# A change to a kernel

A Trainium2 kernel in Tile. Each change is traced through the code before it is run; then its result is given, and at the end why.

## The inputs

From the reference program:

~~~python
D_MODEL = 1024
BATCH = 1
SEQ = 2048
DEPTH = 1
N_META = 16
BLOCK = 128
WINDOW = 128
HEAD_DIM = 64
ATT_Q_HEADS = D_MODEL // HEAD_DIM
ATT_KV_HEADS = max(ATT_Q_HEADS // 8, 1)
ATT_GROUP = ATT_Q_HEADS // ATT_KV_HEADS
ATT_WIDTH = ATT_Q_HEADS * HEAD_DIM
ATT_KV_WIDTH = ATT_KV_HEADS * HEAD_DIM
ROPE_THETA = 10000.0
RWKV_HEAD = 64
RWKV_HEADS = D_MODEL // RWKV_HEAD
RWKV_WIDTH = RWKV_HEADS * RWKV_HEAD
DECAY_LORA = 64
ICLR_LORA = 64
RWKV_SHIFT_WIDTH = 3 * RWKV_WIDTH + DECAY_LORA + ICLR_LORA
RMS_EPS = 1e-6
GN_EPS = 64e-5
NEG_INF = -1e30
SPLIT_SIZES = (ATT_WIDTH, ATT_KV_WIDTH, ATT_KV_WIDTH, ATT_WIDTH, RWKV_WIDTH, RWKV_WIDTH, RWKV_WIDTH, DECAY_LORA, ICLR_LORA, RWKV_WIDTH, D_MODEL, D_MODEL)
IN_WIDTH = 2 * ATT_WIDTH + 2 * ATT_KV_WIDTH + 4 * RWKV_WIDTH + DECAY_LORA + ICLR_LORA + 2 * D_MODEL
kernel_name = 'hybrid_swa_sink_rwkv7_gated_merge'
_drawn_inputs = setup_inputs
def setup_inputs(seed: int = 0) -> dict:
    key = jax.random.key(seed)
    ks = jax.random.split(key, 20)
    f32 = jnp.float32
    def nrm(k, shape, s):
        return jax.random.normal(k, shape, f32) * s
    L = DEPTH
    return {
        'x': nrm(ks[0], (BATCH, SEQ, D_MODEL), 1.0),
        'meta_tokens': nrm(ks[1], (N_META, D_MODEL), 1.0),
        'norm_w': 1.0 + nrm(ks[2], (L, D_MODEL), 0.05),
        'w_in': nrm(ks[3], (L, D_MODEL, IN_WIDTH), D_MODEL ** -0.5),
        'att_sinks': nrm(ks[4], (L, ATT_Q_HEADS), 1.0),
        'rk_mu': jax.random.uniform(ks[5], (L, RWKV_SHIFT_WIDTH), f32, 0.0, 1.0),
        'rk_w0': jax.random.uniform(ks[6], (L, RWKV_WIDTH), f32, -6.0, -1.0),
        'rk_w2': nrm(ks[7], (L, DECAY_LORA, RWKV_WIDTH), 0.1),
        'rk_a0': nrm(ks[8], (L, RWKV_WIDTH), 0.5),
        'rk_a2': nrm(ks[9], (L, ICLR_LORA, RWKV_WIDTH), 0.5 * ICLR_LORA ** -0.5),
        'rk_k_k': 0.85 + nrm(ks[10], (L, RWKV_WIDTH), 0.05),
        'rk_k_a': 1.0 + nrm(ks[11], (L, RWKV_WIDTH), 0.05),
        'rk_r_k': nrm(ks[12], (L, RWKV_HEADS, RWKV_HEAD), 0.1),
        'rk_ln_w': 1.0 + nrm(ks[13], (L, RWKV_WIDTH), 0.05),
        'rk_ln_b': nrm(ks[14], (L, RWKV_WIDTH), 0.01),
        'w_branch_att': nrm(ks[15], (L, ATT_WIDTH, D_MODEL), ATT_WIDTH ** -0.5),
        'w_branch_rwkv': nrm(ks[16], (L, RWKV_WIDTH, D_MODEL), RWKV_WIDTH ** -0.5),
        'w_out': nrm(ks[17], (L, D_MODEL, D_MODEL), D_MODEL ** -0.5),
        'final_norm_w': 1.0 + nrm(ks[18], (D_MODEL,), 0.05),
    }
def setup_inputs(seed=0):
    import zlib
    import numpy as np
    out = dict(_drawn_inputs(seed))
    spreads = {}
    factors = {'att_sinks': 37.835,
     'rk_w2': 4.74,
     'rk_k_k': 10.205,
     'rk_k_a': 3.175,
     'rk_ln_w': 3.577,
     'rk_ln_b': 27.452}
    for name, (base, spread) in spreads.items():
        noise = np.random.default_rng([zlib.crc32(name.encode()), seed]).standard_normal(out[name].shape)
        drawn = base * np.exp(spread * noise) if base else spread * noise
        out[name] = __import__('jax').numpy.asarray(drawn.astype(out[name].dtype))
    for name, factor in factors.items():
        out[name] = (out[name] * factor).astype(out[name].dtype)
    return out
~~~

## The kernel

This version passes the check below. Parts that the changes do not touch are left out, as marked.

~~~python
import math
from contextlib import ExitStack
import numpy as np
import concourse.bass as bass
import concourse.tile as tile
from concourse import mybir
from concourse._compat import with_exitstack
F32 = mybir.dt.float32
F32R = mybir.dt.float32r
F16 = mybir.dt.float16
BF16 = mybir.dt.bfloat16
I32 = mybir.dt.int32
AF = mybir.ActivationFunctionType
ALU = mybir.AluOpType
AX = mybir.AxisListType
PSUM = bass.MemoryType.PSUM
DRAM = bass.MemoryType.DRAM
P = 128
D = 1024
KT = D // P
SEQ = 2048
META = 16
T = SEQ + META
NH = 16
C = 64
CAP = 5 * C
GC = 9
COL = {}
# ... lines 29 to 33 left out
DECAY = math.exp(-0.5)
RSQRT_MAGIC = 1597463007.0
EXPONENT = 0x7F800000
W3 = {"k": "k", "r": "r", "v": "v", "lo": "v"}
PR = {"mu_r": 0, "mu_k": 8, "mu_v": 16, "mu_lo": 24, "w0": 32, "a0": 40, "k_k": 48, "k_a": 56, "r_k": 64,
      "ln_w": 72, "ln_b": 80}
NPR = 88
class K:
    def __init__(self, tc, ins, scratch):
        self.tc, self.nc = tc, tc.nc
        self.i = ins
        self.s = scratch
        self.pin = True
    def mm(self, *a, **k):
        r = self.nc.tensor.matmul(*a, **k)
        return self.tc.keep_in_program_order(r) if self.pin else r
    def tr(self, *a):
        r = self.nc.tensor.transpose(*a)
        return self.tc.keep_in_program_order(r) if self.pin else r
    def constants(self, ctx):
        nc, tc, i = self.nc, self.tc, self.i
        c = ctx.enter_context(tc.tile_pool(name="const", bufs=1))
        self.cpool = c
        def ones(shape, name):
            t = c.tile(shape, F32, name=name, tag=name)
            nc.gpsimd.memset(t, 1.0)
            return t
        def keep(t, pattern, base, mult, op, fill=0.0):
            nc.gpsimd.affine_select(out=t, in_=t, pattern=pattern, compare_op=op, fill=fill, base=base,
                                    channel_multiplier=mult)
        self.ident = ones([P, P], "ident")
        keep(self.ident, [[-1, P]], 0, 1, ALU.is_equal)
        self.two = ones([P, 2], "two")
        nc.gpsimd.memset(self.two[0:64, 1:2], 0.0)
        nc.gpsimd.memset(self.two[64:128, 0:1], 0.0)
        self.mA = ones([P, P], "mA")
        for r0 in (0, 64):
            keep(self.mA[r0:r0 + 64, 0:64], [[1, 64]], -1, -1, ALU.is_ge)
            keep(self.mA[r0:r0 + 64, 64:128], [[1, 64]], 0, -1, ALU.is_ge)
        self.one_row = ones([1, P], "one_row")
        self.scan1 = c.tile([P, CAP], BF16, name="scan1", tag="scan1")
        nc.gpsimd.memset(self.scan1, 1.0)
        nc.gpsimd.memset(self.scan1.rearrange("p (c t) -> p c t", t=C)[:, :, 0:1], 0.0)
        self.eps = c.tile([P, 1], F32, name="eps", tag="eps")
        nc.gpsimd.memset(self.eps, 1e-6)
    def params(self):
        nc, tc, i, c = self.nc, self.tc, self.i, self.cpool
        with tc.tile_pool(name="par", bufs=1, side="right") as pool, tc.tile_pool(name="par_ps", bufs=1, space=PSUM, side="right") as pp:
            rows = pool.tile([P, P], F32, name="rows")
# ... lines 83 to 88 left out
            pt = pp.tile([P, P], F32, name="pt")
            self.tr(pt, rows, self.ident)
            self.par = c.tile([P, NPR], F32, name="par", tag="par")
            nc.vector.tensor_copy(self.par, pt[:, :NPR])
        self.mu2 = c.tile([P, 25, 2], F32, name="mu2", tag="mu2")
        nc.vector.tensor_copy(self.mu2[:, :, 0], self.par[:, 0:25])
        nc.vector.tensor_scalar(self.mu2[:, :, 1], self.par[:, 0:25], -1.0, 1.0, op0=ALU.mult, op1=ALU.add)
        self.hp = c.tile([P, 32], F32, name="hp", tag="hp")
# ... lines 97 to 99 left out
    def pcol(self, name, p):
        return self.par[:, PR[name] + p:PR[name] + p + 1]
    def fetch(self, key):
        nc = self.nc
        name, p = key
        c0 = COL[name] + p * P
        if name in W3:
            raw = self.w3pool.tile([P, KT, P], F32, name="wraw", tag="wraw", bufs=2)
        else:
            raw = self.wpool.tile([P, KT, P], F32, name="wraw", tag="wraw", bufs=1)
        nc.sync.dma_start(raw, self.i["w_in"][0, :, c0:c0 + P].rearrange("(k p) c -> p k c", p=P))
        self.wraw[key] = raw, None, None
    def measure(self, key):
# ... lines 113 to 116 left out
        sc = self.wpool.tile([P, 8], F32, name="wsc", tag="wsc", bufs=8)
# ... lines 118 to 121 left out
        row = self.wdr.tile([1, P], F32, name="wm", tag="wm")
        all_ = self.wpool.tile([P, P], F32, name="wall", tag="wall", bufs=2)
# ... lines 124 to 126 left out
    def ready(self, key):
# ... lines 128 to 142 left out
        hi = pool.tile([P, KT, P], F16, name="whi", tag="whi" + tag)
        lo = pool.tile([P, KT, P], F16, name="wlo", tag="wlo" + tag)
# ... lines 145 to 152 left out
    def w_in(self, name, p):
        key = name, p
        if key not in self.wready:
            self.ready(key)
        return self.wready.pop(key)
    def proj(self, out, w, c0, c1):
        hi, lo = w[:2]
        n = 0
        for k in range(KT):
            for a, b in ((hi, self.uh), (hi, self.ul), (lo, self.uh)):
                self.mm(out, lhsT=a[:, k], rhs=b[:, k, c0:c1], start=(n == 0), stop=(n == 3 * KT - 1))
                n += 1
            if k < KT - 1:
                yield c1 - c0
    def u_scale(self, ctx):
        nc, tc, i = self.nc, self.tc, self.i
        pool = ctx.enter_context(tc.tile_pool(name="u", bufs=1))
        self.uh = pool.tile([P, KT, 2 + T], F16, name="uh", tag="uh")
        self.ul = pool.tile([P, KT, 2 + T], F16, name="ul", tag="ul")
        self.ud = pool.tile([P, 1], F32, name="ud", tag="ud")
        self.hd = {n: self.cpool.tile([P, 8], F32, name="hd", tag="hd" + n) for n in ("ga", "gr")}
    def make_u(self):
        nc, tc, i = self.nc, self.tc, self.i
        p1, p2, ps = self.u1, self.u2, self.ups
        nw = p1.tile([P, D], F32, name="nw")
        nc.sync.dma_start(nw, i["norm_w"].to_broadcast((P, D)))
        sc = p1.tile([P, 4], F32, name="usc")
# ... lines 180 to 190 left out
        def turn(x, n, c0):
            for g in range(2):
                pt = ps.tile([P, 4, P], F32, name="pt", tag="pt")
                for k in range(4):
                    kk = 4 * g + k
                    self.tr(pt[:, k, :n], x[:n, kk * P:(kk + 1) * P], self.ident[:n, :n])
                h = self.uh[:, 4 * g:4 * g + 4, c0:c0 + n]
                nc.scalar.activation(h, pt[:, :, :n], AF.Copy, scale=us)
                nc.vector.scalar_tensor_tensor(self.ul[:, 4 * g:4 * g + 4, c0:c0 + n], pt[:, :, :n], us, h, op0=ALU.mult,
                                               op1=ALU.subtract)
        ahead = []
        for src, n, c0 in jobs:
            x = p2.tile([P, D], F32, name="x", tag="x", bufs=6)
            nc.sync.dma_start(x[:n], src)
            sq = p2.tile([P, D], F32, name="sq", tag="sq")
            ss = p2.tile([P, 1], F32, name="ss", tag="ss", bufs=4)
# ... lines 207 to 217 left out
    def mus(self, w, idx, pool):
        t = pool.tile([P, 2], F32, name="mus", tag="mus", bufs=8)
        self.nc.vector.tensor_scalar(t, self.mu2[:, idx, :], w[2], None, op0=ALU.mult)
        return t
    def mix(self, z, pz, n, pad, mu):
        nc = self.nc
        if pad:
            nc.gpsimd.memset(z[:, 0:pad], 0.0)
        nc.scalar.activation(z[:, pad:pad + n], pz[:, 2:2 + n], AF.Identity, scale=mu[:, 1:2])
        nc.vector.scalar_tensor_tensor(z[:, pad:pad + n], pz[:, 1:1 + n], mu[:, 0:1], z[:, pad:pad + n], op0=ALU.mult,
                                       op1=ALU.add)
    def span(self, c, n):
        if c == 0:
            return 0, META + (n - 1) * C, C - META
        return META + (c - 1) * C, META + (c + n - 1) * C, 0
    def first(self, pairs, fills, outer):
# ... lines 234 to 238 left out
        with ExitStack() as ctx:
            self.wpool = ctx.enter_context(tc.tile_pool(name="w", bufs=2))
            self.wdr = ctx.enter_context(tc.tile_pool(name="wd", bufs=4, space=DRAM))
            right = ctx.enter_context(ExitStack())
            self.p3 = right.enter_context(tc.tile_pool(name="r3", bufs=2, side="right"))
            self.w3pool = right.enter_context(tc.tile_pool(name="w3", bufs=1, side="right"))
            lo = self.lo = self.p3.tile([P, (T + C - META)], F32, name="lo", tag="lo", bufs=1)
            with ExitStack() as c2:
                self.u1 = c2.enter_context(tc.tile_pool(name="u1", bufs=1))
                self.u2 = c2.enter_context(tc.tile_pool(name="u2", bufs=2))
                self.ups = c2.enter_context(tc.tile_pool(name="ups", bufs=3, space=PSUM))
                pq = c2.enter_context(tc.tile_pool(name="uq", bufs=3, space=PSUM))
# ... lines 251 to 258 left out
                def project(nm, c, n):
                    if nm not in w:
                        w[nm] = self.w_in(nm, 0)
                    pz = pq.tile([P, 512], F32, name="pz", tag="pz")
# ... lines 263 to 266 left out
                    else:
                        yield from self.proj(pz[:, :n - c], w[nm], 2 + c, 2 + n)
                        t = self.u2.tile([P, 512], F32, name="t", tag="t")
# ... lines 270 to 302 left out
            self.p2 = ctx.enter_context(tc.tile_pool(name="r2", bufs=2))
            self.dr = ctx.enter_context(tc.tile_pool(name="rd", bufs=2, space=DRAM))
            self.pq = ctx.enter_context(tc.tile_pool(name="rq", bufs=2, space=PSUM))
            self.px = ctx.enter_context(tc.tile_pool(name="rx", bufs=1, space=PSUM))
            self.pa = right.enter_context(tc.tile_pool(name="ra", bufs=3, space=PSUM, side="right"))
# ... lines 308 to 319 left out
            for s in range(len(todo) + 1):
# ... lines 321 to 336 left out
                else:
                    p, gi = todo[s]
                    g = {"p": p, "gi": gi, "chunks": groups[gi], "g0": groups[gi][0][0],
                         "gn": sum(n for _, n in groups[gi]), "z": z}
                    nxt = todo[s + 1][0] if gi == n4 - 1 and s + 1 < len(todo) else None
                    tracks.append((self.prepare(g), [1, 1] + [1] * 16, 0.0, 0.45))
                    tracks.append((self.inverse(g), [8] + [1] * 32, 0.45, 1.0))
                    upto = (total - 3) * (s + 1) // len(todo) if s + 1 < len(todo) else total
                    if gi == 0:
                        upto = max(upto, 4 * (queue.index(("gr", p)) + 1))
# ... lines 347 to 361 left out
    def units(self, n):
        for _ in range(n):
            next(self.br)
            yield 768
    def mixed(self, steps, n, proj, nxt, w3, z, soon):
        self.w3next = w3
        a = max(n - 1, (n + 1) // 2)
# ... lines 369 to 395 left out
        at = 0
# ... lines 397 to 406 left out
    def w3(self, p):
        r = {}
        for n, (nm, mun) in enumerate((("k", "mu_k"), ("r", "mu_r"), ("v", "mu_v"))):
            w = self.w_in(nm, p)
            r[nm] = w, self.mus(w, PR[mun] + p, self.wpool)
        return r
    def projections(self, p, grp, w3, z):
        for c, n in grp:
            a, b, pad = self.span(c, n)
            for nm in "krv":
                w, mu = w3[nm]
                pz = self.pq.tile([P, 512], F32, name="pz", tag="pz")
                yield from self.proj(pz[:, :b - a + 2], w, a, b + 2)
                zt = self.p3.tile([P, CAP], F32, name="z" + nm, tag="z" + nm, bufs=3)
                self.mix(zt, pz, b - a, pad, mu)
                z[nm, p, c] = zt
                yield b - a + 2
    def fill_steps(self, tiles):
        nc = self.nc
        for n, (nm, m) in enumerate(tiles):
            w = self.w_in(nm, m)
            d, hd = w[2:]
            for s in range(4):
# ... lines 430 to 433 left out
                pz = self.pq.tile([P, 512], F32, name="pz", tag="pz")
                yield from self.proj(pz, w, c0, c0 + 512)
                t = self.wpool.tile([P, 512], F32, name="ft", tag="ft")
# ... lines 437 to 444 left out
    def prepare(self, g):
        nc, tc, i, p2, px = self.nc, self.tc, self.i, self.p2, self.px
        p, g0, gn, z, lo = g["p"], g["g0"], g["gn"], g["z"], self.lo
        if g["gi"] == 0:
            lw = self.lw = self.p3.tile([P, P], F32, name="lw", tag="lw")
            nc.sync.dma_start(lw[0:64], i["rk_w2"][0, :, p * P:(p + 1) * P])
            nc.sync.dma_start(lw[64:128], i["rk_a2"][0, :, p * P:(p + 1) * P])
            S = self.S[p] = p2.tile([P, P], F32, name="S", tag="S")
            nc.gpsimd.memset(S, 0.0)
        lw = self.lw
        AR = g["AR"] = p2.tile([P, GC, 2, C], F32, name="AR", tag="AR")
        Am = g["Am"] = p2.tile([P, GC, 2, P], F32, name="Am", tag="Am")
        BT = g["BT"] = p2.tile([P, GC, P], F32, name="BT", tag="BT")
        VS = g["VS"] = p2.tile([P, GC, P], F32, name="VS", tag="VS")
        bv = g["bv"] = p2.tile([P, GC * C], F32, name="bv", tag="bv")
        DC = g["DC"] = p2.tile([P, GC], F32, name="DC", tag="DC")
        sq = self.p3.tile([P, GC * C], F32, name="sq", tag="BK", bufs=1)
        off = 0
        blocks = []
        for c, n in g["chunks"]:
            w = n * C
            nc.scalar.activation(sq[:, off:off + w], z["k", p, c][:, :w], AF.Square, scale=self.pcol("k_k", p))
            blocks += [off + min(b, w - P) for b in range(0, w, P)]
            off += w
        parts = [self.part(g, c, n) for c, n in g["chunks"]]
        nb = 2 * len(blocks)
        pa = self.pa.tile([P, 512], F32, name="pa", tag="aux")
        for j, b in enumerate(blocks):
            for r in (0, 64):
                self.mm(pa[r:r + 64, 2 * j:2 * j + 2], lhsT=sq[:, b + r:b + r + 64], rhs=self.two, start=True, stop=True)
        y = self.p3.tile([P, 10], F32, name="yn", tag="yn")
        nc.vector.tensor_scalar(y[:, :nb], pa[:, :nb], 1e-24, None, op0=ALU.max)
        self.rsqrt_small(y[:, :nb], 0.0, p2)
        g["y"] = [y[:, :nb - 4], y[:, nb - 4:nb]]
        yield
        for j in (0, 0, 0, 0, 0, 1, 1, 0, 0, 0, 0, 1, 1, 1, 1, 1, 1):
            next(parts[j], None)
            yield
    def spread(self, v, w, tags):
        r = []
        for j in range(0, w, 2 * P):
            nb = min(2, -(-(w - j) // P))
            x = self.p3.tile([P, CAP], F32, name="hx", tag=tags.pop(0), bufs=1)
            x = x[:, :nb * P].rearrange("p (b c) -> p b c", c=C)
            self.nc.scalar.copy(x, v[:, j // 64:j // 64 + 2 * nb].unsqueeze(2).to_broadcast((P, 2 * nb, C)))
            r += [x[:, 2 * n:2 * n + 2].rearrange("p b c -> p (b c)") for n in range(nb)]
        return r
    def heads(self, out, x, w):
        for j, xj in enumerate(x):
            b = min(j * P, w - P)
            self.tr(out[:, b:b + P], xj, self.ident)
    def part(self, g, c, n):
        nc, tc, i, p2, px = self.nc, self.tc, self.i, self.p2, self.px
        p, g0, z, lo, lw = g["p"], g["g0"], g["z"], self.lo, self.lw
        AR, Am, BT, VS, bv, DC = (g[nm] for nm in ("AR", "Am", "BT", "VS", "bv", "DC"))
        cg = c - g0
        w = n * C
        v3 = lambda t: t[:, :w].rearrange("p (c t) -> p c t", t=C)
        zk, zr, zv = (z[nm, p, c] for nm in "krv")
        def tmp(nm, bufs=1):
            return self.p3.tile([P, CAP], F32, name=nm, tag=nm, bufs=bufs)
        pa = self.pa.tile([P, 512], F32, name="pa", tag="aux")
# ... lines 507 to 510 left out
        L = tmp("L")
        nc.vector.tensor_tensor_scan(L[:, :w], self.scan1[:, :w], ld[:, :w], 0.0, op0=ALU.mult, op1=ALU.add)
        Dt = self.p3.tile([P, CAP // C, C + 1], F32, name="Dt", tag="Dt", bufs=1)
# ... lines 514 to 519 left out
        pa = self.pa.tile([P, 512], F32, name="pa", tag="aux")
# ... lines 521 to 534 left out
        pa = self.pa.tile([P, 512], F32, name="pa", tag="aux")
        self.heads(pa, hx, w)
        y = tmp("L")
        nc.vector.scalar_tensor_tensor(y[:, :w], zk[:, :w], self.pcol("k_k", p), pa[:, :w], op0=ALU.mult,
                                       op1=ALU.mult)
        BK = self.p3.tile([P, CAP // C, 2, C], F32, name="BK", tag="BK", bufs=1)
        nc.vector.tensor_tensor(BK[:, :n, 0, :], v3(kp), v3(Di), op=ALU.mult)
        nc.vector.tensor_tensor(BK[:, :n, 1, :], v3(y), v3(ta), op=ALU.mult)
        nc.vector.scalar_tensor_tensor(AR[:, cg:cg + n, 0, :], v3(y), -1.0, Dt[:, :n, 0:C], op0=ALU.mult,
                                       op1=ALU.mult)
        nc.gpsimd.tensor_tensor(AR[:, cg:cg + n, 1, :], v3(zr), Dt[:, :n, 1:C + 1], op=ALU.mult)
        yield
        for c1 in range(0, n, 4):
            c2 = min(n, c1 + 4)
            pt = self.pa.tile([P, 4, P], F32, name="pt", tag="aux")
            for j in range(c1, c2):
                self.tr(pt[0:64, j - c1, :], zv[:, j * C:(j + 1) * C], self.ident)
            nc.scalar.copy(VS[0:64, cg + c1:cg + c2, :], pt[0:64, :c2 - c1, :])
        yield
        nb = -(-w // P)
        pa = self.pa.tile([P, 512], F32, name="pa", tag="aux")
# ... lines 556 to 559 left out
        bn = self.p3.tile([P, 6], F32, name="bn", tag="bn")
# ... lines 561 to 563 left out
        for c1 in range(0, n, 4):
            c2 = min(n, c1 + 4)
            pt = self.pa.tile([P, 4, P], F32, name="pt", tag="aux")
            for j in range(c1, c2):
                self.tr(pt[:, j - c1, :], BK[:, j], self.ident)
            nc.scalar.copy(BT[:, cg + c1:cg + c2, :], pt[:, :c2 - c1, :])
        yield
        pa = self.pa.tile([P, 512], F32, name="pa", tag="aux")
# ... lines 572 to 576 left out
        for c1 in range(0, n, 4):
            c2 = min(n, c1 + 4)
            m = c2 - c1
            pA = [self.pa.tile([P, 4, P], F32, name="pA", tag="aux") for _ in range(2)]
            for j in range(c1, c2):
                for h in range(2):
                    hs = slice(64 * h, 64 * h + 64)
                    self.mm(pA[h][:, j - c1, :], lhsT=BK[hs, j], rhs=AR[hs, cg + j], start=True, stop=True)
            for h in range(2):
                nc.vector.tensor_tensor(Am[:, cg + c1:cg + c2, h, :], pA[h][:, :m, :],
                                        self.mA.unsqueeze(1).to_broadcast((P, m, P)), op=ALU.mult)
            if c2 < n:
                yield
    def inverse(self, g):
        nc, p2, gn, Am = self.nc, self.p2, g["gn"], g["Am"]
        n = 4 * gn
        Q = P // n
        W = -(-32 // Q)
        d1 = self.dr.tile([4 * GC, 32, 32], F32, name="d1", tag="d1")
        d2 = self.dr.tile([4 * GC, 32, 32], F32, name="d2", tag="d2")
        TM = g["TM"] = p2.tile([P, 2 * GC, C], F32, name="TM", tag="TM")
        ni = 2 * gn
        for b in range(2):
            nc.sync.dma_start(d1[b * ni:b * ni + ni].rearrange("c s t -> s c t"),
                              Am[64 + 32 * b:96 + 32 * b, :gn, :, 32 * b:32 * b + 32].rearrange("s c h t -> s (c h) t"))
        M = self.p3.tile([P, 32, 32], F32, name="M", tag="M", bufs=1)
        Y = self.p3.tile([P, 11, 32], F32, name="Y", tag="Y", bufs=1)[:, :W]
        X = self.p3.tile([P, 11 * 31], F32, name="X", tag="X", bufs=1)
        for q in range(Q):
            nc.sync.dma_start(M[q * n:(q + 1) * n], d1[:n])
        nc.sync.dma_start(Y, self.i["unit"][Q - 3, :, :W * 32].rearrange("p (w t) -> p w t", t=32))
        yield
        r = slice(0, Q * n)
        for j in range(31):
            m, k = j // Q + 1, 31 - j
            x = X[r, :m * k].rearrange("p (m k) -> p m k", k=k)
            nc.vector.tensor_tensor(x, Y[r, :m, j:j + 1].to_broadcast((Q * n, m, k)),
                                    M[r, j:j + 1, j + 1:32].to_broadcast((Q * n, m, k)), op=ALU.mult)
            nc.vector.tensor_tensor(Y[r, :m, j + 1:32], Y[r, :m, j + 1:32], x, op=ALU.add)
            yield
        for q in range(Q):
            w = -(-(32 - q) // Q)
            nc.sync.dma_start(d2[:n, q::Q, :], Y[q * n:(q + 1) * n, :w])
        nc.gpsimd.memset(TM[32:64, :ni, 0:32], 0.0)
        for r0, b, c0 in ((0, 0, 0), (96, 1, 0), (32, 1, 32)):
            nc.sync.dma_start(TM[r0:r0 + 32, :ni, c0:c0 + 32], d2[b * ni:b * ni + ni].rearrange("c s t -> s c t"))
    def chain_stages(self, g):
        return [1] * (3 * -(-g["gn"] // 8)) + [1, 1, 2] * g["gn"]
    def chain(self, g):
        nc, p2, px = self.nc, self.p2, self.px
        p, g0, gn, Am, TM, AR, VS, BT, DC, bv = (g[n] for n in ("p", "g0", "gn", "Am", "TM", "AR", "VS", "BT", "DC", "bv"))
        S = self.S[p]
        ni = 2 * gn
        for c1 in range(0, ni, 16):
            c2 = min(ni, c1 + 16)
            pt = px.tile([P, 16, 32], F32, name="pt", tag="tr")
            for j in range(c1, c2):
                self.tr(pt[0:32, j - c1, :], TM[0:32, j, 0:32], self.ident[0:32, 0:32])
            nc.scalar.copy(TM[64:96, c1:c2, 0:32], pt[0:32, :c2 - c1, :])
            yield
            pt = px.tile([P, 16, 32], F32, name="pt", tag="tr")
            for j in range(c1, c2):
                self.mm(pt[96:128, j - c1, :], lhsT=Am[64:96, j // 2, j % 2, 32:64],
                                 rhs=TM[64:96, j, 0:32], start=True, stop=True)
            nc.scalar.copy(TM[96:128, c1:c2, 32:64], pt[96:128, :c2 - c1, :])
            yield
            pt = px.tile([P, 16, 32], F32, name="pt", tag="tr")
# ... lines 644 to 648 left out
        for cg in range(gn):
            SD = p2.tile([P, P], F32, name="SD", tag="SD")
            with self.tc.high_priority():
                nc.scalar.mul(SD, S, DC[:, cg:cg + 1])
            G = px.tile([P, P], F32, name="G", tag="G")
            self.mm(G, lhsT=AR[:, cg], rhs=S, start=True, stop=False, skip_group_check=True)
            for h in range(2):
                hc = slice(64 * h, 64 * h + 64)
                self.mm(G[:, hc], lhsT=Am[0:64, cg, h, :], rhs=VS[0:64, cg, hc], start=False, stop=False,
                                 skip_group_check=True)
            R = p2.tile([64, P], F32, name="R", tag="R")
            with self.tc.high_priority():
                nc.vector.tensor_copy(R, G[0:64])
            yield
            X2 = px.tile([P, 192], F32, name="X2", tag="X2")
            for h in range(2):
                hc = slice(64 * h, 64 * h + 64)
                self.mm(X2[64:128, hc], lhsT=TM[0:64, 2 * cg + h, :], rhs=R[:, hc], start=True, stop=True)
            with self.tc.high_priority():
                nc.vector.tensor_copy(VS[64:128, cg, :], X2[64:128, 0:128])
            yield
            for h in range(2):
                hc = slice(64 * h, 64 * h + 64)
                self.mm(X2[hc, 128:192], lhsT=BT[:, cg, hc], rhs=VS[:, cg, hc], start=True, stop=True)
            for h in range(2):
                hc = slice(64 * h, 64 * h + 64)
                self.mm(G[64:128, hc], lhsT=Am[64:128, cg, h, 64:128], rhs=VS[64:128, cg, hc],
                                 start=False, stop=(h == 1), skip_group_check=True)
            for h in range(2):
                hc = slice(64 * h, 64 * h + 64)
                with self.tc.high_priority():
                    nc.vector.scalar_tensor_tensor(S[hc, hc], X2[hc, 128:192], DC[hc, cg:cg + 1], SD[hc, hc],
                                                   op0=ALU.mult, op1=ALU.add)
            ca = g0 + cg - 1
            if ca < 0:
                yield
                continue
            if ca % 8 == 0:
                yt = g["yt"] = p2.tile([P, 4, 2, C], F32, name="yt", tag="yt", bufs=1)
                bs = g["bs"] = p2.tile([P, 8, 8], F32, name="bs", tag="bs")
            blk = ca // 2
            nc.scalar.copy(yt[64 * (ca % 2):64 * (ca % 2) + 64, blk % 4], G[64:128].rearrange("p (h d) -> p h d", h=2))
            if ca % 2 == 1:
                for h in range(2):
                    j = 2 * (blk % 4) + h
# ... lines 694 to 696 left out
    def norm(self, g):
        nc, p2, px = self.nc, self.p2, self.px
        p, g0, gn, yt, bs, bv = (g[n] for n in ("p", "g0", "gn", "yt", "bs", "bv"))
        self.rsqrt_small(bs[:, :, 7], 64e-5, p2)
        c0 = (g0 + gn - 9) * C
        th = self.wpool.tile([P, 512], F32, name="th", tag="ft")
        nc.sync.dma_start(th, self.s["gr"][p * P:(p + 1) * P, c0:c0 + 512])
        pt = px.tile([P, 4, P], F32, name="pt", tag="tr")
# ... lines 705 to 716 left out
    def rsqrt_small(self, v, eps, pool):
        nc = self.nc
        n = v.shape[1]
        w = pool.tile([P, 4, 16], F32, name="rs", tag="rs")
        a, y, t = (w[:, j, :n] for j in range(3))
        yi = w[:, 1, :n].bitcast(I32)
        nc.vector.tensor_scalar(a, v, eps, None, op0=ALU.add)
        nc.vector.tensor_scalar(yi, a.bitcast(I32), -0.5, RSQRT_MAGIC, op0=ALU.mult, op1=ALU.add)
        for it in range(3):
            nc.vector.tensor_tensor(t, y, y, op=ALU.mult)
            nc.vector.scalar_tensor_tensor(t, t, -0.5, a, op0=ALU.mult, op1=ALU.mult)
            nc.vector.scalar_tensor_tensor(v if it == 2 else y, t, 1.5, y, op0=ALU.add, op1=ALU.mult)
    def attention(self, ctx):
        nc, tc, i = self.nc, self.tc, self.i
        N, NB = 256, 2
        p1 = ctx.enter_context(tc.tile_pool(name="a1", bufs=1))
        p2 = ctx.enter_context(tc.tile_pool(name="a2", bufs=2))
        pss = ctx.enter_context(tc.tile_pool(name="ass", bufs=1, space=PSUM))
        pst = ctx.enter_context(tc.tile_pool(name="ast", bufs=1, space=PSUM))
        mc = p1.tile([P, P], F32, name="mc")
# ... lines 737 to 739 left out
        mp = p1.tile([P, P], F32, name="mp")
        nc.vector.tensor_scalar(mp, mc, -1.0, 1.0, op0=ALU.mult, op1=ALU.add)
        mqf = p1.tile([P, P], F32, name="mqf")
# ... lines 743 to 745 left out
        mq = p1.tile([P, 4, P], I32, name="mq")
        for h in range(4):
            nc.vector.tensor_copy(mq[:, h, :], mqf)
        neg = p1.tile([P, P], F32, name="neg")
        nc.gpsimd.memset(neg, -1e30)
        mz = p1.tile([P, P], I32, name="mz")
        nc.gpsimd.memset(mqf[:, P - META:P], 0.0)
        nc.vector.tensor_copy(mz, mqf)
        sink = p1.tile([P, NH], F32, name="sink")
        nc.sync.dma_start(sink, i["att_sinks"].to_broadcast((P, NH)))
        sinks = p1.tile([P, 4, 2, 2], F32, name="sinks")
        nc.vector.tensor_copy(sinks, sink.rearrange("p (q a e) -> p q e a", a=2, e=2))
        def tables(x0, n):
            cs = p2.tile([P, 2, N], F32, name="cs", tag="cs")
            nc.sync.dma_start(cs[:, :, :n], i["rope"][:, :, x0:x0 + n].rearrange("a p c -> p a c"))
            return cs
        def rope_load(src, r0, m, c0, n, tag):
            raw, rot = (p2.tile([P, m, N], F32, name=tag + str(j), tag=tag + str(j), bufs=1) for j in range(2))
            raw, rot = raw[:, :, :n], rot[:, :, :n]
            x = src[r0:r0 + m * P, c0:c0 + n].rearrange("(m p) c -> p m c", p=P)
            nc.sync.dma_start(raw, x)
            for a in range(4):
                b = 32 * (a ^ 1)
                nc.sync.dma_start(rot[32 * a:32 * a + 32], x[b:b + 32])
            return raw, rot
        def rope(raw, rot, cs):
            m, n = raw.shape[1:]
            cos, sin = (cs[:, a:a + 1, :n].to_broadcast((P, m, n)) for a in range(2))
            nc.gpsimd.tensor_tensor(raw, raw, cos, op=ALU.mult)
            nc.vector.tensor_tensor(rot, rot, sin, op=ALU.mult)
            nc.gpsimd.tensor_tensor(raw, raw, rot, op=ALU.add)
        halves = [(h, slice(64 * h, 64 * h + 64), slice(64 - 64 * h, 128 - 64 * h)) for h in range(2)]
        def keys(a, n, cs, kh, kl, vt, first):
            k = rope_load(self.s["ka"], 0, 1, a, n, "lk")
            vT = p2.tile([P, N], F32, name="vT", tag="vT")
# ... lines 781 to 798 left out
            pt = pst.tile([P, 4, P], F32, name="pt", tag="pt", bufs=2)
# ... lines 800 to 802 left out
        def both(a, b):
            for _ in zip(a, b):
                yield
            next(b, None)
        def window(seg, last):
            kh, kl = (p2.tile([P, 2, P + N], F32R, name=nm, tag=nm) for nm in ("kh", "kl"))
            vt = p2.tile([P, 1 + NB, P], F32, name="vt", tag="vt")
# ... lines 810 to 820 left out
        def queries(seg, quad, w):
            c0, r0 = seg * N, quad * 2 * P
            x = rope_load(self.s["q"], r0, 2, c0, N, "lq")
            yield
            rope(*x, w[3])
            yield
            q = p2.tile([P, 2, 2, N], F32R, name="qs", tag="qs")
            for h, r, r2 in halves:
                nc.scalar.copy(q[r, :, h, :], x[0][r])
                nc.gpsimd.tensor_tensor(q[r2, :, h, :], x[0][r], q[r, :, h, :].bitcast(F32), op=ALU.subtract)
            yield q
        def gate(seg, quad):
            c0, r0 = seg * N, quad * 2 * P
            g = p2.tile([P, 2, N], F32, name="g", tag="g", bufs=3)
            nc.sync.dma_start(g, self.s["ga"][r0:r0 + 2 * P, c0:c0 + N].rearrange("(t p) c -> p t c", p=P))
            return g
        def scores(it):
# ... lines 838 to 841 left out
            s = pss.tile([P, 4, 2 * P], F32, name="s", tag="s")
# ... lines 843 to 848 left out
            m = it["m"] = p2.tile([P, 4, P], F32, name="m", tag="m", bufs=4)
# ... lines 850 to 854 left out
            st = p2.tile([P, 20], F32, name="st", tag="st", bufs=3)
# ... lines 856 to 865 left out
        def normalise(it):
            m = it["m"]
            sm, es, rc = it["st"]
            nc.vector.tensor_tensor(sm, sm, es, op=ALU.add)
            nc.vector.reciprocal(rc, sm)
            nc.vector.tensor_tensor(m, m, rc.unsqueeze(2).to_broadcast((P, 4, P)), op=ALU.mult)
        def turn(it):
            pt = pst.tile([P, 4, P], F32, name="pt", tag="pt", bufs=2)
            for j in range(4):
                self.tr(pt[:, j, :], it["m"][:, j, :], self.ident)
            pp = it["pp"] = p2.tile([P, 4, P], F32, name="pp", tag="pp")
            pc = it["pc"] = p2.tile([P, 4, P], F32, name="pc", tag="pc")
            nc.vector.tensor_tensor(pc, pt, mc.unsqueeze(1).to_broadcast((P, 4, P)), op=ALU.mult)
            nc.vector.tensor_tensor(pp, pt, mp.unsqueeze(1).to_broadcast((P, 4, P)), op=ALU.mult)
        def values(it):
            vt, bb = it["w"][2], it["bb"]
            kvs = slice(64 * (it["quad"] // 2), 64 * (it["quad"] // 2) + 64)
            o = pst.tile([P, 2, P], F32, name="o", tag="o")
# ... lines 884 to 947 left out
    def load_split(self, src, shape, name, pool, bufs):
        nc = self.nc
        raw = self.bpools[-1].tile(shape, F32, name="raw", tag="raw", bufs=4 if len(self.bpools) == 2 else 1)
        nc.sync.dma_start(raw, src)
        hi = pool.tile(shape, F32R, name=name + "h", tag=name + "h", bufs=bufs)
        lo = pool.tile(shape, F32R, name=name + "l", tag=name + "l", bufs=bufs)
        def split():
            nc.scalar.copy(hi, raw)
            (nc.gpsimd if name == "x" else nc.vector).tensor_tensor(lo, raw, hi.bitcast(F32), op=ALU.subtract)
        return hi, lo, split
    def load_x(self, src, s):
        r, splits = [], []
        pool = self.bpools[self.nx % 2]
        self.nx += 1
        for h in range(2):
            hi, lo, split = self.load_split(src[h * 512:h * 512 + 512, s * 256:s * 256 + 256].rearrange("(k p) c -> p k c", p=P),
                                     [P, 4, 256], "x", pool, 2)
            splits.append(split)
            r += [(hi[:, k], lo[:, k]) for k in range(4)]
        return r, splits
    def load_w(self, m, name):
        w = self.i[name][0]
        if name == "w_out":
            src = w[m * P:(m + 1) * P, :].rearrange("p (k c) -> p k c", c=P)
        else:
            src = w[:, m * P:(m + 1) * P].rearrange("(k p) c -> p k c", p=P)
        early = m < 4
        return self.load_split(src, [P, KT, P], "w", self.bpools[0 if early else 1], 4 if early else 8 - 4)
    def product(self, out, pairs):
        n, last = 0, 3 * len(pairs) - 1
        for (ah, al), (bh, bl) in pairs:
            for a, b in ((ah, bh), (ah, bl), (al, bh)):
                self.mm(out, lhsT=a, rhs=b, start=(n == 0), stop=(n == last))
                n += 1
            yield
    def begin(self, outer):
        nc, tc = self.nc, self.tc
        self.bpools = [outer.enter_context(tc.tile_pool(name="b1", bufs=2, side="right"))]
        self.bq = outer.enter_context(tc.tile_pool(name="bq", bufs=3, space=PSUM, side="right"))
# ... lines 987 to 1000 left out
    def branches(self, outer):
# ... lines 1002 to 1006 left out
        for nm, nxt, gate, dst in (("rw", "w_branch_att", "mr", "mg"), ("att", "w_out", "ma", "mm")):
            for s in range(n):
                cs = slice(s * 256, s * 256 + 256)
                for m in range(8):
# ... lines 1011 to 1016 left out
                    if m % 2 == 0:
                        rs = lambda t, m=m: t[m * P:(m + 2) * P, cs].rearrange("(j p) c -> p j c", p=P)
                        g = p1.tile([P, 2, 256], F32, name="g", tag="g")
                        nc.sync.dma_start(g, rs(self.s[gate]))
                        if nm == "att":
                            r = p2.tile([P, 2, 256], F32, name="r", tag="r")
                            nc.sync.dma_start(r, rs(self.s["mg"]))
                    pz = pq.tile([P, 256], F32, name="pz", tag="pz")
# ... lines 1025 to 1049 left out
    def output(self, ctx, out):
        nc, tc, i = self.nc, self.tc, self.i
        p1 = ctx.enter_context(tc.tile_pool(name="o1", bufs=1))
        p2 = ctx.enter_context(tc.tile_pool(name="o2", bufs=2))
        pq = ctx.enter_context(tc.tile_pool(name="oq", bufs=2, space=PSUM))
        fw = p1.tile([P, D], F32, name="fw")
# ... lines 1056 to 1058 left out
        for b in range(SEQ // P):
# ... lines 1060 to 1067 left out
            xr = p2.tile([P, D], F32, name="xr", tag="xr")
            nc.sync.dma_start(xr, i["x"][0, rows, :])
            pz = pq.tile([P, 2, 512], F32, name="po", tag="po")
# ... lines 1071 to 1076 left out
            ss = p2.tile([P, 1], F32, name="ss", tag="ss")
# ... lines 1078 to 1082 left out
SCRATCH = {n: D for n in ("q", "ga", "gr", "ma", "mr", "att", "rw", "mg", "mm")}
@with_exitstack
def hybrid(ctx: ExitStack, tc: tile.TileContext, ins, out):
    dp = ctx.enter_context(tc.tile_pool(name="dram", bufs=1, space=DRAM))
    s = {}
    for n, rows in list(SCRATCH.items()) + [("ka", P), ("va", P)]:
        s[n] = dp.tile([rows, SEQ if n in SCRATCH else T], F32, name="s_" + n, tag="s_" + n)
    k = K(tc, ins, s)
    k.constants(ctx)
    with ExitStack() as c2:
        with ExitStack() as c1:
            k.S = {}
# ... lines 1095 to 1097 left out
        k.bpools.append(c2.enter_context(tc.tile_pool(name="b2", bufs=2)))
# ... lines 1099 to 1110 left out
def rope_tables():
    inv = (1.0 / (np.float32(10000.0) ** (np.arange(32, dtype=np.float32) / np.float32(32)))).astype(np.float32)
    ang = np.arange(T, dtype=np.float32)[None, :] * inv[:, None]
    cos, sin = np.cos(ang).astype(np.float32), np.sin(ang).astype(np.float32)
    return np.stack([np.tile(cos, (4, 1)), np.concatenate([-sin, sin, -sin, sin])]).astype(np.float32)
_INS = ["x", "meta_tokens", "norm_w", "w_in", "att_sinks", "rk_mu", "rk_w0", "rk_w2", "rk_a0", "rk_a2", "rk_k_k",
        "rk_k_a", "rk_r_k", "rk_ln_w", "rk_ln_b", "w_branch_att", "w_branch_rwkv", "w_out", "final_norm_w"]
def extra_inputs():
    unit = np.zeros((2, P, 352), np.float32)
    for j, (q, n) in enumerate(((3, 36), (4, 32))):
        for r in range(q * n):
            for i in range(-(-32 // q)):
                if q * i + r // n < 32:
                    unit[j, r, 32 * i + q * i + r // n] = 1.0
    return {"rope": rope_tables(), "unit": unit}
def kernel(**inputs):
# ... lines 1127 to 1132 left out
    for name, a in given.items():
        arrays[f"in_{name}"] = a
        args[name] = nc.dram_tensor(f"in_{name}", a.shape, mybir.dt.from_np(a.dtype), kind="ExternalInput").ap()
    out = nc.dram_tensor("out", (SEQ, D), F32, kind="ExternalOutput").ap()
# ... lines 1137 to 1141 left out
~~~

## The check

Each version is built for the chip and then run in the instruction-level simulator with its race detector on. The run must end, and the outputs must be finite and agree with the reference within bounds. A version can fail by a data race, a semaphore race, a deadlock, NaN or inf, wrong values, a read of memory that it has not written, or a refusal by the build. The simulator fills memory that was never written with NaN and refuses most reads of bytes that still belong to an earlier tile. Tile gives a tile its slot at its first write; tiles of one tag take their slots in the order in which the code first writes them, while other ready work may be reordered; a deadlock over slots is found when the kernel is built.

## Change 1, to the kernel above

~~~diff
--- before.py
+++ after.py
@@ -339,6 +339,8 @@
                     g = {"p": p, "gi": gi, "chunks": groups[gi], "g0": groups[gi][0][0],
                          "gn": sum(n for _, n in groups[gi]), "z": z}
                     nxt = todo[s + 1][0] if gi == n4 - 1 and s + 1 < len(todo) else None
+                    if prev is not None and gi:
+                        prev["next"] = g
                     tracks.append((self.prepare(g), [1, 1] + [1] * 16, 0.0, 0.45))
                     tracks.append((self.inverse(g), [8] + [1] * 32, 0.45, 1.0))
                     upto = (total - 3) * (s + 1) // len(todo) if s + 1 < len(todo) else total
@@ -449,13 +451,13 @@
             lw = self.lw = self.p3.tile([P, P], F32, name="lw", tag="lw")
             nc.sync.dma_start(lw[0:64], i["rk_w2"][0, :, p * P:(p + 1) * P])
             nc.sync.dma_start(lw[64:128], i["rk_a2"][0, :, p * P:(p + 1) * P])
-            S = self.S[p] = p2.tile([P, P], F32, name="S", tag="S")
-            nc.gpsimd.memset(S, 0.0)
         lw = self.lw
-        AR = g["AR"] = p2.tile([P, GC, 2, C], F32, name="AR", tag="AR")
-        Am = g["Am"] = p2.tile([P, GC, 2, P], F32, name="Am", tag="Am")
+        Q = g["Q"] = p2.tile([P, GC, 3, P], F32, name="Q", tag="Q")
         BT = g["BT"] = p2.tile([P, GC, P], F32, name="BT", tag="BT")
         VS = g["VS"] = p2.tile([P, GC, P], F32, name="VS", tag="VS")
+        if g["gi"] == 0:
+            for h in (slice(0, 64), slice(64, P)):
+                nc.gpsimd.memset(VS[h, 0, h], 0.0)
         bv = g["bv"] = p2.tile([P, GC * C], F32, name="bv", tag="bv")
         DC = g["DC"] = p2.tile([P, GC], F32, name="DC", tag="DC")
         sq = self.p3.tile([P, GC * C], F32, name="sq", tag="BK", bufs=1)
@@ -496,7 +498,8 @@
     def part(self, g, c, n):
         nc, tc, i, p2, px = self.nc, self.tc, self.i, self.p2, self.px
         p, g0, z, lo, lw = g["p"], g["g0"], g["z"], self.lo, self.lw
-        AR, Am, BT, VS, bv, DC = (g[nm] for nm in ("AR", "Am", "BT", "VS", "bv", "DC"))
+        Q, BT, VS, bv, DC = (g[nm] for nm in ("Q", "BT", "VS", "bv", "DC"))
+        AR = Q[:, :, 0].rearrange("p c (x t) -> p c x t", t=C)
         cg = c - g0
         w = n * C
         v3 = lambda t: t[:, :w].rearrange("p (c t) -> p c t", t=C)
@@ -537,19 +540,22 @@
         y = tmp("L")
         nc.vector.scalar_tensor_tensor(y[:, :w], zk[:, :w], self.pcol("k_k", p), pa[:, :w], op0=ALU.mult,
                                        op1=ALU.mult)
-        BK = self.p3.tile([P, CAP // C, 2, C], F32, name="BK", tag="BK", bufs=1)
+        BK = self.p3.tile([P, CAP // C, 3, C], F32, name="BK", tag="BK", bufs=1)
         nc.vector.tensor_tensor(BK[:, :n, 0, :], v3(kp), v3(Di), op=ALU.mult)
+        nc.scalar.copy(BK[:, :n, 2, :], BK[:, :n, 0, :])
         nc.vector.tensor_tensor(BK[:, :n, 1, :], v3(y), v3(ta), op=ALU.mult)
         nc.vector.scalar_tensor_tensor(AR[:, cg:cg + n, 0, :], v3(y), -1.0, Dt[:, :n, 0:C], op0=ALU.mult,
                                        op1=ALU.mult)
         nc.gpsimd.tensor_tensor(AR[:, cg:cg + n, 1, :], v3(zr), Dt[:, :n, 1:C + 1], op=ALU.mult)
+        nc.scalar.copy(Q[64:P, cg:cg + n, 2, :], Q[64:P, cg:cg + n, 0, :])
         yield
         for c1 in range(0, n, 4):
             c2 = min(n, c1 + 4)
             pt = self.pa.tile([P, 4, P], F32, name="pt", tag="aux")
             for j in range(c1, c2):
                 self.tr(pt[0:64, j - c1, :], zv[:, j * C:(j + 1) * C], self.ident)
-            nc.scalar.copy(VS[0:64, cg + c1:cg + c2, :], pt[0:64, :c2 - c1, :])
+            for r, r2 in ((slice(64, P), slice(0, 64)), (slice(0, 64), slice(64, P))):
+                nc.scalar.copy(VS[r, cg + c1:cg + c2, r2], pt[0:64, :c2 - c1, r2])
         yield
         nb = -(-w // P)
         pa = self.pa.tile([P, 512], F32, name="pa", tag="aux")
@@ -561,12 +567,11 @@
         nc.vector.tensor_copy(bn[:, :2 * nb], pa[:, :2 * nb])
         hx = self.spread(bn, w, ["L", "ld"])
         yield
-        for c1 in range(0, n, 4):
-            c2 = min(n, c1 + 4)
-            pt = self.pa.tile([P, 4, P], F32, name="pt", tag="aux")
-            for j in range(c1, c2):
-                self.tr(pt[:, j - c1, :], BK[:, j], self.ident)
-            nc.scalar.copy(BT[:, cg + c1:cg + c2, :], pt[:, :c2 - c1, :])
+        for h, r in enumerate((slice(0, 64), slice(64, P))):
+            pt = self.pa.tile([P, 8, C], F32, name="pt", tag="aux")
+            for j in range(n):
+                self.tr(pt[:, j, :], BK[r, j, 1 - h:3 - h].rearrange("p x t -> p (x t)"), self.ident[r, r])
+            nc.scalar.copy(BT[:, cg:cg + n, r], pt[:, :n, :])
         yield
         pa = self.pa.tile([P, 512], F32, name="pa", tag="aux")
         self.heads(pa, hx, w)
@@ -581,14 +586,18 @@
             for j in range(c1, c2):
                 for h in range(2):
                     hs = slice(64 * h, 64 * h + 64)
-                    self.mm(pA[h][:, j - c1, :], lhsT=BK[hs, j], rhs=AR[hs, cg + j], start=True, stop=True)
+                    self.mm(pA[h][:, j - c1, :], lhsT=BK[hs, j, 1 - h:3 - h].rearrange("p x t -> p (x t)"),
+                            rhs=Q[hs, cg + j, 2 * h], start=True, stop=True)
             for h in range(2):
-                nc.vector.tensor_tensor(Am[:, cg + c1:cg + c2, h, :], pA[h][:, :m, :],
-                                        self.mA.unsqueeze(1).to_broadcast((P, m, P)), op=ALU.mult)
+                for r0 in (0, 64):
+                    r = slice(r0, r0 + 64)
+                    slot = 1 if r0 == 64 * h else 2 * h
+                    nc.vector.tensor_tensor(Q[r, cg + c1:cg + c2, slot, :], pA[h][r, :m, :],
+                                            self.mA[r].unsqueeze(1).to_broadcast((64, m, P)), op=ALU.mult)
             if c2 < n:
                 yield
     def inverse(self, g):
-        nc, p2, gn, Am = self.nc, self.p2, g["gn"], g["Am"]
+        nc, p2, gn, Q_ = self.nc, self.p2, g["gn"], g["Q"]
         n = 4 * gn
         Q = P // n
         W = -(-32 // Q)
@@ -597,8 +606,10 @@
         TM = g["TM"] = p2.tile([P, 2 * GC, C], F32, name="TM", tag="TM")
         ni = 2 * gn
         for b in range(2):
-            nc.sync.dma_start(d1[b * ni:b * ni + ni].rearrange("c s t -> s c t"),
-                              Am[64 + 32 * b:96 + 32 * b, :gn, :, 32 * b:32 * b + 32].rearrange("s c h t -> s (c h) t"))
+            for h in range(2):
+                r = 64 * h + 32 * b
+                nc.sync.dma_start(d1[b * ni + h:b * ni + ni:2].rearrange("c s t -> s c t"),
+                                  Q_[r:r + 32, :gn, 1, 32 * b:32 * b + 32])
         M = self.p3.tile([P, 32, 32], F32, name="M", tag="M", bufs=1)
         Y = self.p3.tile([P, 11, 32], F32, name="Y", tag="Y", bufs=1)[:, :W]
         X = self.p3.tile([P, 11 * 31], F32, name="X", tag="X", bufs=1)
@@ -624,21 +635,24 @@
         return [1] * (3 * -(-g["gn"] // 8)) + [1, 1, 2] * g["gn"]
     def chain(self, g):
         nc, p2, px = self.nc, self.p2, self.px
-        p, g0, gn, Am, TM, AR, VS, BT, DC, bv = (g[n] for n in ("p", "g0", "gn", "Am", "TM", "AR", "VS", "BT", "DC", "bv"))
-        S = self.S[p]
+        p, g0, gn, Q, TM, VS, BT, DC = (g[n] for n in ("p", "g0", "gn", "Q", "TM", "VS", "BT", "DC"))
+        T1 = (slice(0, 32), slice(32, 64)), (slice(64, 96), slice(0, 32))
         ni = 2 * gn
         for c1 in range(0, ni, 16):
             c2 = min(ni, c1 + 16)
             pt = px.tile([P, 16, 32], F32, name="pt", tag="tr")
             for j in range(c1, c2):
                 self.tr(pt[0:32, j - c1, :], TM[0:32, j, 0:32], self.ident[0:32, 0:32])
-            nc.scalar.copy(TM[64:96, c1:c2, 0:32], pt[0:32, :c2 - c1, :])
-            yield
-            pt = px.tile([P, 16, 32], F32, name="pt", tag="tr")
+            for h, (r, cs) in enumerate(T1):
+                nc.scalar.copy(TM[r, c1 + h:c2:2, cs], pt[0:32, h:c2 - c1:2, :])
+            yield
+            pt = px.tile([P, 2, 16, 32], F32, name="G", tag="G")
             for j in range(c1, c2):
-                self.mm(pt[96:128, j - c1, :], lhsT=Am[64:96, j // 2, j % 2, 32:64],
-                                 rhs=TM[64:96, j, 0:32], start=True, stop=True)
-            nc.scalar.copy(TM[96:128, c1:c2, 32:64], pt[96:128, :c2 - c1, :])
+                r, cs = T1[j % 2]
+                self.mm(pt[96:128, j % 2, (j - c1) // 2, :], lhsT=Q[r, j // 2, 1, 32:64], rhs=TM[r, j, cs], start=True,
+                        stop=True)
+            nc.scalar.copy(TM[96:128, c1:c2, 32:64].rearrange("p (c h) t -> p h c t", h=2),
+                           pt[96:128, :, :(c2 - c1) // 2, :])
             yield
             pt = px.tile([P, 16, 32], F32, name="pt", tag="tr")
             for j in range(c1, c2):
@@ -648,37 +662,34 @@
             yield
         for cg in range(gn):
             SD = p2.tile([P, P], F32, name="SD", tag="SD")
+            nxt = VS[:, cg + 1] if cg + 1 < gn else g["next"]["VS"][:, 0] if g.get("next") else None
             with self.tc.high_priority():
-                nc.scalar.mul(SD, S, DC[:, cg:cg + 1])
-            G = px.tile([P, P], F32, name="G", tag="G")
-            self.mm(G, lhsT=AR[:, cg], rhs=S, start=True, stop=False, skip_group_check=True)
-            for h in range(2):
-                hc = slice(64 * h, 64 * h + 64)
-                self.mm(G[:, hc], lhsT=Am[0:64, cg, h, :], rhs=VS[0:64, cg, hc], start=False, stop=False,
-                                 skip_group_check=True)
-            R = p2.tile([64, P], F32, name="R", tag="R")
+                nc.scalar.mul(SD, VS[:, cg], DC[:, cg:cg + 1])
+            halves = slice(0, 64), slice(64, P)
+            G = px.tile([P, 2, 512], F32, name="G", tag="G")
+            for h, r in enumerate(halves):
+                self.mm(G[:, h, 0:64], lhsT=Q[:, cg, 2 * h], rhs=VS[:, cg, r], start=True, stop=False, skip_group_check=True)
+            R = p2.tile([64, 2, C], F32, name="R", tag="R")
             with self.tc.high_priority():
-                nc.vector.tensor_copy(R, G[0:64])
-            yield
-            X2 = px.tile([P, 192], F32, name="X2", tag="X2")
-            for h in range(2):
-                hc = slice(64 * h, 64 * h + 64)
-                self.mm(X2[64:128, hc], lhsT=TM[0:64, 2 * cg + h, :], rhs=R[:, hc], start=True, stop=True)
+                nc.vector.tensor_copy(R, G[0:64, :, 0:64])
+            yield
+            X2 = px.tile([P, P], F32, name="X2", tag="tr")
+            for h, r in enumerate(halves):
+                self.mm(X2[r, 0:64], lhsT=TM[0:64, 2 * cg + h, :], rhs=R[:, h], start=True, stop=True)
             with self.tc.high_priority():
-                nc.vector.tensor_copy(VS[64:128, cg, :], X2[64:128, 0:128])
-            yield
-            for h in range(2):
-                hc = slice(64 * h, 64 * h + 64)
-                self.mm(X2[hc, 128:192], lhsT=BT[:, cg, hc], rhs=VS[:, cg, hc], start=True, stop=True)
-            for h in range(2):
-                hc = slice(64 * h, 64 * h + 64)
-                self.mm(G[64:128, hc], lhsT=Am[64:128, cg, h, 64:128], rhs=VS[64:128, cg, hc],
-                                 start=False, stop=(h == 1), skip_group_check=True)
-            for h in range(2):
-                hc = slice(64 * h, 64 * h + 64)
-                with self.tc.high_priority():
-                    nc.vector.scalar_tensor_tensor(S[hc, hc], X2[hc, 128:192], DC[hc, cg:cg + 1], SD[hc, hc],
-                                                   op0=ALU.mult, op1=ALU.add)
+                nc.vector.tensor_copy(VS[0:64, cg, 0:64], X2[0:64, 0:64])
+                nc.scalar.copy(VS[64:P, cg, 64:P], X2[64:P, 0:64])
+            yield
+            for r in halves:
+                self.mm(X2[r, 64:P], lhsT=BT[:, cg, r], rhs=VS[:, cg, r], start=True, stop=True)
+            for h, r in enumerate(halves):
+                self.mm(G[64:128, h, 0:64], lhsT=Q[r, cg, 1, 64:128], rhs=VS[r, cg, r], start=False, stop=True,
+                        skip_group_check=True)
+            if nxt is not None:
+                for r in halves:
+                    with self.tc.high_priority():
+                        nc.vector.scalar_tensor_tensor(nxt[r, r], X2[r, 64:P], DC[r, cg:cg + 1], SD[r, r], op0=ALU.mult,
+                                                       op1=ALU.add)
             ca = g0 + cg - 1
             if ca < 0:
                 yield
@@ -687,7 +698,7 @@
                 yt = g["yt"] = p2.tile([P, 4, 2, C], F32, name="yt", tag="yt", bufs=1)
                 bs = g["bs"] = p2.tile([P, 8, 8], F32, name="bs", tag="bs")
             blk = ca // 2
-            nc.scalar.copy(yt[64 * (ca % 2):64 * (ca % 2) + 64, blk % 4], G[64:128].rearrange("p (h d) -> p h d", h=2))
+            nc.scalar.copy(yt[64 * (ca % 2):64 * (ca % 2) + 64, blk % 4], G[64:128, :, 0:64])
             if ca % 2 == 1:
                 for h in range(2):
                     j = 2 * (blk % 4) + h
@@ -1091,7 +1102,6 @@
     k.constants(ctx)
     with ExitStack() as c2:
         with ExitStack() as c1:
-            k.S = {}
             k.u_scale(c1)
             k.first(range(8), [(n, m) for n in ("q", "ga", "mr", "ma") for m in range(8)], c2)
         br = k.br
~~~

### Trace

1. Hunks in order.
 - `first`: sets `prev["next"] = g` when `gi > 0`.
 - `prepare`: tags `AR`, `Am` and `S` go. `Q` [P,9,3,128] arrives, and two 64x64 blocks of `VS` chunk 0 are zeroed for `gi == 0`.
 - `part`: `AR` becomes a view of Q slot 0. BK gains a third slice. Q[64:128] slot 2 is a copy of slot 0. v goes to VS in crossed halves. BT is built by half-height transposes. Masked products go to Q slots 0, 1 and 2.
 - `inverse`: four DMAs into `d1` instead of two.
 - `chain`: new temporaries in TM. Tag `G` becomes two banks, tag `X2` goes, and X2 takes tag `tr`. The state lives in VS.
 - The `yt` copy has a new source, and `k.S` is removed.

2. Space. AR took 9·2·64·4 = 4608 bytes and Am took 9216, together 13824. Q takes 9·3·128·4 = 13824, also with two buffers. S frees 2·512 = 1024 on the left. BK goes from 2560 to 3840, so +1280 on the right; its tag mate `sq` is 2304. The net is +256 bytes, and the full total cannot be formed from printed lines. PSUM in `first`: rq holds 2, ra 3, and rx was tr+G+X2 = 3 and is now tr 1 + G 2 = 3. The sum stays 8 banks.

3. Does `BK[..., 1-h:3-h]` match its partners? h=0 takes slices 1,2 = (b, k copy), so output rows 0:64 are b and rows 64:128 are k. h=1 takes slices 0,1 = (k, b). Slots by `1 if r0 == 64 * h else 2 * h`:
 - h=0: rows 0:64 to slot 1, rows 64:128 to slot 0.
 - h=1: rows 0:64 to slot 2, rows 64:128 to slot 1.

 Slot 0 is therefore [a,r of head 0; k product of head 0]. Slot 2 is [k product of head 1; a,r of head 1]. Slot 1 holds each head's b product on its own rows. The mask `mA` has the same pattern on both row halves, so the exchanged rows see the right mask.

4. Is head 1's AR destroyed before use? Q[64:128] slot 0 is overwritten by the h=0 mask product. Its copy `nc.scalar.copy(Q[64:P, cg:cg + n, 2, :], ...)` is issued before that overwrite, after the vector and gpsimd writes. The matmul for h=1 reads `Q[hs, cg + j, 2 * h]`, slot 2. Tile orders the later overwrite behind the copy. Lines 556 to 559 and 572 to 576 are left out and could read AR, but they precede the overwrite in issue order too.

5. PSUM in `part`. BT: `pt` [P,8,64] is 2048 bytes, with n at most 5. Each transpose has input [64,128], identity [64,64] on the same partitions and output [128,64]. The Trainium skill's PSUM page says different row tiles must not write one bank at once; here rows 0:64 and 64:128 use separate `pt` tiles, and likewise `pA[0]`, `pA[1]`. BT columns 0:64 have rows (b,k) and columns 64:128 have rows (k,b).

6. VS contents. `pt` rows are time and columns are channels. Head 0's v goes to VS[64:128, ., 0:64], and head 1's to VS[0:64, ., 64:128]. The remaining diagonal blocks are state and later u. Pairing with BT: head 0 has u rows 0:64 against b and v rows 64:128 against k; head 1 has v against k and u against b. They agree.

7. Who writes the state before `nc.scalar.mul(SD, VS[:, cg], ...)`? For chunk 0 with gi=0, the memset. For cg ≥ 1, the previous trip's `scalar_tensor_tensor(nxt[r, r], ...)`. For chunk 0 of a later group, the last trip of the preceding group through `g["next"]["VS"][:, 0]`. The name exists because `prepare(g)` creates VS at its first resume, from position 0.0, while the last trip of the other chain comes at the end of its track. `weave`, and the lines where `prev` and its chain track are set, are left out. The last group of a pair has no `next` (the following group has gi=0), so nothing is written. The v blocks of VS are disjoint from the state blocks, so all 128x128 is written when read.

8. `inverse`, gn=9, ni=18. b=0,h=0: d1[0:18:2], 9 rows from Q_[0:32]. b=0,h=1: d1[1:18:2], 9 rows from Q_[64:96]. b=1,h=1: d1[19:36:2], 9 rows from Q_[96:128]. Index b·ni+2c+h is the old `(c h)` order, and all 36 rows are written before `M` reads `d1[:n]`. The integer `Q` does not hide the tile, which is `Q_` here.

9. `chain` prelude. c1=0, c2=16: even j go to TM[0:32, 0:16:2, 32:64], odd j to TM[64:96, 1:16:2, 0:32], 8 each. c1=16, c2=18: one each. The second matmul has lhsT Q[0:32, j//2, 1, 32:64] for even j and Q[64:96, ...] for odd, with rhs on the same partitions. Its `pt` [P,2,16,32] is 4096 bytes; `j % 2` selects the bank, so row tile 0 and row tile 64 never share one. The copy to TM[96:128] has shape [32,2,8,32] on both sides, then [32,2,1,32].
 Lines 644 to 648 are left out. TM[0:32, even, 32:64] holds a temporary that the third product has to replace. The old code had no printed writer for TM[0:32, :, 32:64], and the main loop reads it, so the unseen lines must write it.

10. Main loop, cg=0. G[:,0,0:64] and G[:,1,0:64] lie in separate banks, K=128, start=True. For head 0: AR·S + k product·v; rows 0:64 are the a part. R is [64,2,64] from G[0:64,:,0:64]; one instruction may read several PSUM banks. X2[r,0:64] uses TM[0:64] for both heads: one row tile, two column halves. u goes to VS[0:64,cg,0:64] by vector and VS[64:128,cg,64:128] by scalar. The two readers share a bank but not a quadrant.

11. Accumulation. The PSUM page says a start matmul clears bits over the bank in the quadrants written. Between G's first write and `G[64:128, h, 0:64]` with start=False, nothing else writes bank h of G, so the bits are set and the sum is added. X2's second start=True in its bank only clears bits; X2[r,0:64] never accumulates. Head 1's accumulation (rows 64:128) is in bank 1, head 0's (rows 0:64) in bank 0.

12. Can X2 in tag `tr` (one buffer) lock up? X2 lives across one yield with pinned matmuls on each side. A `tr` tile first written by another track in that gap would wait for X2 while X2's second matmuls stand behind it. Printed users of `tr` are chain's prelude, sequential with the loop, and `norm`. `part` and `prepare` fetch px but their printed lines allocate only `aux`. How `norm` is scheduled is left out. It reads `yt`, which has one buffer and is filled at the chain's last chunk, which suggests it follows the chain rather than splitting one.

13. Other waits. SD reads VS[:, cg] before u overwrites it, which Tile orders. Removed `S` has no printed reader left. For ca = -1, G's lower half has no reader, but the next G matmul spans all rows and overlaps the earlier row tile on the PE. `yt` gets [64,2,64] from G[64:128,:,0:64], same order as before. State update: X2·DC + S·DC, unchanged.

14. Weighing. No printed line gives a fault. The riskiest new access is the state block of VS chunk 0 across groups, closed by `prev["next"] = g` and, for gi=0, by the memset. What remains is the shared `tr` slot against the unseen schedule of `norm`, and 256 extra bytes. The forecast is a pass, with a deadlock over `tr` as the first alternative.

Verdict before the run: it passes the check (chance of passing: 82 in 100).

### Result

The version passed the check.

## Why change 1 passed

A near version failed with a data race:

~~~text
PsumBankConflict: PSUM bank conflict (core 0): PE WRITE(pt_1600) and the earlier PE WRITE(pt_1600) both use PSUM bank 6, partitions 0-31, and nothing orders them: the earlier instruction is PE instruction #1396 and engine PE is only synchronized with PE instructions through #1369. PSUM collision: two Tensor Engine matmuls from different row tiles (stationary operands at SBUF partitions 0 and 64, tiling mode 64x128) write the same PSUM bank quadrant (partitions 0-127 and 0-127) without ordering. The PE array runs different row tiles of one tiling mode concurrently; on trn2 this is NRT error 1004 (PSUM_COLLISION) at 4 or more fp32 columns per matmul and silently wrong sums at 1-2 columns.
[cut]
~~~

From that version to this one (the hunks that bear on the fault; one other is left out):

~~~diff
--- before.py
+++ after.py
@@ -568,11 +568,9 @@
         hx = self.spread(bn, w, ["L", "ld"])
         yield
-        for c1 in range(0, n, 4):
-            c2 = min(n, c1 + 4)
-            pt = self.pa.tile([P, 4, P], F32, name="pt", tag="aux")
-            for j in range(c1, c2):
-                for h, r in enumerate((slice(0, 64), slice(64, P))):
-                    self.tr(pt[:, j - c1, r], BK[r, j, 1 - h:3 - h].rearrange("p x t -> p (x t)"), self.ident[r, r])
-            nc.scalar.copy(BT[:, cg + c1:cg + c2, :], pt[:, :c2 - c1, :])
+        for h, r in enumerate((slice(0, 64), slice(64, P))):
+            pt = self.pa.tile([P, 8, C], F32, name="pt", tag="aux")
+            for j in range(n):
+                self.tr(pt[:, j, :], BK[r, j, 1 - h:3 - h].rearrange("p x t -> p (x t)"), self.ident[r, r])
+            nc.scalar.copy(BT[:, cg:cg + n, r], pt[:, :n, :])
         yield
         pa = self.pa.tile([P, 512], F32, name="pa", tag="aux")
@@ -649,9 +647,11 @@
                 nc.scalar.copy(TM[r, c1 + h:c2:2, cs], pt[0:32, h:c2 - c1:2, :])
             yield
-            pt = px.tile([P, 16, 32], F32, name="pt", tag="tr")
+            pt = px.tile([P, 2, 16, 32], F32, name="G", tag="G")
             for j in range(c1, c2):
                 r, cs = T1[j % 2]
-                self.mm(pt[96:128, j - c1, :], lhsT=Q[r, j // 2, 1, 32:64], rhs=TM[r, j, cs], start=True, stop=True)
-            nc.scalar.copy(TM[96:128, c1:c2, 32:64], pt[96:128, :c2 - c1, :])
+                self.mm(pt[96:128, j % 2, (j - c1) // 2, :], lhsT=Q[r, j // 2, 1, 32:64], rhs=TM[r, j, cs], start=True,
+                        stop=True)
+            nc.scalar.copy(TM[96:128, c1:c2, 32:64].rearrange("p (c h) t -> p h c t", h=2),
+                           pt[96:128, :, :(c2 - c1) // 2, :])
             yield
             pt = px.tile([P, 16, 32], F32, name="pt", tag="tr")
@@ -667,15 +667,14 @@
                 nc.scalar.mul(SD, VS[:, cg], DC[:, cg:cg + 1])
             halves = slice(0, 64), slice(64, P)
-            G = px.tile([P, P], F32, name="G", tag="G")
+            G = px.tile([P, 2, 512], F32, name="G", tag="G")
             for h, r in enumerate(halves):
-                self.mm(G[:, r], lhsT=Q[:, cg, 2 * h], rhs=VS[:, cg, r], start=(h == 0), stop=False,
-                        skip_group_check=True)
-            R = p2.tile([64, P], F32, name="R", tag="R")
+                self.mm(G[:, h, 0:64], lhsT=Q[:, cg, 2 * h], rhs=VS[:, cg, r], start=True, stop=False, skip_group_check=True)
+            R = p2.tile([64, 2, C], F32, name="R", tag="R")
             with self.tc.high_priority():
-                nc.vector.tensor_copy(R, G[0:64])
-            yield
-            X2 = px.tile([P, P], F32, name="X2", tag="X2")
+                nc.vector.tensor_copy(R, G[0:64, :, 0:64])
+            yield
+            X2 = px.tile([P, P], F32, name="X2", tag="tr")
             for h, r in enumerate(halves):
-                self.mm(X2[r, 0:64], lhsT=TM[0:64, 2 * cg + h, :], rhs=R[:, r], start=True, stop=True)
+                self.mm(X2[r, 0:64], lhsT=TM[0:64, 2 * cg + h, :], rhs=R[:, h], start=True, stop=True)
             with self.tc.high_priority():
                 nc.vector.tensor_copy(VS[0:64, cg, 0:64], X2[0:64, 0:64])
@@ -685,5 +684,5 @@
                 self.mm(X2[r, 64:P], lhsT=BT[:, cg, r], rhs=VS[:, cg, r], start=True, stop=True)
             for h, r in enumerate(halves):
-                self.mm(G[64:128, r], lhsT=Q[r, cg, 1, 64:128], rhs=VS[r, cg, r], start=False, stop=(h == 1),
+                self.mm(G[64:128, h, 0:64], lhsT=Q[r, cg, 1, 64:128], rhs=VS[r, cg, r], start=False, stop=True,
                         skip_group_check=True)
             if nxt is not None:
~~~

The risky place is the split of full-height work into products whose stationary operands start at SBUF partitions 0 and 64. The near version put both transposes of `BK[r, j, 1 - h:3 - h]` into one tile with `pt[:, j - c1, r]`. Its message names `pt_1600`, stationaries at 0 and 64, mode 64x128 and outputs on partitions 0-127; among the printed PE writes only that loop fits.

This version runs `for h, r in enumerate(...)` outside and takes a fresh `pt` for each h, so each bank sees one row tile. The kernel before the change was safe because its transposes took all 128 rows of `BK[:, j]`.

The same rule covers two more places. The prelude writes `pt[96:128, j % 2, ...]`, one bank per row tile. The late products write `G[64:128, h, 0:64]` in `G` of `[P, 2, 512]`, one bank per head. The near version had both pairs in one bank; the printed message does not report them (not run separately). The second bank of `G` is paid for by moving `X2` to tag `tr`, so the pool still needs three banks.

On a chip. No chip run of this version is shown, and a pass in the simulator leaves that open.

The trace in hindsight. The forecast was right. Step 5 decided it: "must not write one bank at once", closed by separate `pt` and `pA` tiles; step 9 found the same for `j % 2`, and step 11 placed the two heads of `G` in banks 0 and 1. Recounted: three pool banks before and after, 19:36:2 gives 9 rows, and +1280 less 1024 is +256 bytes.

Step 7 rested on the unseen `weave` and `prev` lines, step 9 on the unseen third product of the prelude, and step 12 on a guess about when `norm` runs. The result settles for the build and simulator that `tr` does not deadlock, that the pools fit, and that the state block is written before it is read.

To carry over. When a full-height TensorE product is split into halves whose stationary operands start at different SBUF partitions, check that the halves write different PSUM banks or quadrants, or that a wait or an explicit drain orders them, since program order on PE does not order different row tiles of one tiling mode.
